# Vector-engine ordering around the shared activation buffer in the MoE expert loop

A Trainium2 kernel in raw Bass, reviewed for correctness before it was run.

## The reference

~~~python
import jax, jax.numpy as jnp
from jax import lax
import numpy as np
D_MODEL = 1024
BATCH = 1
SEQ = 256
DEPTH = 2
N_A_LAYERS = DEPTH // 2
N_B_LAYERS = DEPTH - N_A_LAYERS
N_DENSE = (DEPTH + 1) // 2
N_MOE = DEPTH // 2
DN_HEADS = 8
DN_DK = 128
DN_DV = 128
DN_CONV = 4
DN_CHUNK = 64
SW_Q_HEADS = 16
SW_KV_HEADS = 4
SW_HEAD_DIM = 64
SW_WINDOW = 128
SW_BLOCK = 128
D_FF = 2816
N_EXPERTS = 8
TOP_K = 2
D_EXPERT = 2816
DEEP_ALPHA = (2 * DEPTH) ** 0.25
DEEP_BETA = (8 * DEPTH) ** -0.25
LN_EPS = 1e-5
RMS_EPS = 1e-6
kernel_name = "yoco_deltanet_swa_sink_alibi_moe_deepnorm"
def layer_norm(x, g, b):
    xf = x.astype(jnp.float32)
    mu = jnp.mean(xf, axis=-1, keepdims=True)
    xc = xf - mu
    var = jnp.mean(xc * xc, axis=-1, keepdims=True)
    y = xc * lax.rsqrt(var + LN_EPS) * g.astype(jnp.float32) + b.astype(jnp.float32)
    return y.astype(x.dtype)
def l2_normalize(a):
    return a * lax.rsqrt(jnp.sum(a * a, axis=-1, keepdims=True) + RMS_EPS)
def causal_short_conv(x, w):
    K = w.shape[0]
    T = x.shape[1]
    xp = jnp.pad(x, ((0, 0), (K - 1, 0), (0, 0)))
    return sum(xp[:, i:i + T] * w[i] for i in range(K))
def gated_delta_chunked(q, k, v, g, beta):
    B_, T, H, dk = q.shape
    dv = v.shape[-1]
    C = DN_CHUNK
    N = T // C
    def chunks(a):
        a = a.reshape((B_, N, C, H) + a.shape[3:])
        return jnp.moveaxis(a, 3, 1)
    q, k, v, g, beta = chunks(q), chunks(k), chunks(v), chunks(g), chunks(beta)
    G = jnp.cumsum(g, axis=-1)
    idx = jnp.arange(C)
    incl = idx[:, None] >= idx[None, :]
    strict = idx[:, None] > idx[None, :]
    decay = jnp.exp(jnp.where(incl, G[..., :, None] - G[..., None, :], -jnp.inf))
    kb = k * beta[..., None]
    vb = v * beta[..., None]
    L = jnp.where(strict, jnp.einsum('bhncd,bhnsd->bhncs', kb, k) * decay, 0.0)
    eye = jnp.eye(C, dtype=q.dtype)
    rhs = jnp.concatenate([vb, kb * jnp.exp(G)[..., None]], axis=-1)
    sol = lax.linalg.triangular_solve(eye + L, rhs, left_side=True, lower=True,
                                      unit_diagonal=True)
    U = sol[..., :dv]
    W = sol[..., dv:]
    Aqk = jnp.einsum('bhncd,bhnsd->bhncs', q, k) * decay
    qg = q * jnp.exp(G)[..., None]
    kdec = k * jnp.exp(G[..., -1:] - G)[..., None]
    glast = jnp.exp(G[..., -1])
    xs = tuple(jnp.moveaxis(a, 2, 0) for a in (U, W, qg, Aqk, kdec, glast))
    def step(S, inp):
        u, w, qc, aqk, kd, gl = inp
        v_new = u - jnp.einsum('bhck,bhkv->bhcv', w, S)
        o = jnp.einsum('bhck,bhkv->bhcv', qc, S) + jnp.einsum('bhcs,bhsv->bhcv', aqk, v_new)
        S = S * gl[..., None, None] + jnp.einsum('bhck,bhcv->bhkv', kd, v_new)
        return S, o
    S0 = jnp.zeros((B_, H, dk, dv), q.dtype)
    _, o = lax.scan(step, S0, xs)
    return o.transpose(1, 0, 3, 2, 4).reshape(B_, T, H, dv)
def deltanet_mixer(x, w_in, conv_w, a_log, dt_bias, norm_w, w_out):
    B_, T, _ = x.shape
    H, dk, dv = DN_HEADS, DN_DK, DN_DV
    proj = x @ w_in
    n_qkv = 2 * H * dk + H * dv
    qkv = proj[..., :n_qkv]
    z = proj[..., n_qkv:n_qkv + H * dv]
    b_logit = proj[..., n_qkv + H * dv:n_qkv + H * dv + H]
    a_logit = proj[..., n_qkv + H * dv + H:]
    qkv = jax.nn.silu(causal_short_conv(qkv, conv_w)).astype(jnp.float32)
    q = qkv[..., :H * dk].reshape(B_, T, H, dk)
    k = qkv[..., H * dk:2 * H * dk].reshape(B_, T, H, dk)
    v = qkv[..., 2 * H * dk:].reshape(B_, T, H, dv)
    q = l2_normalize(q) * (dk ** -0.5)
    k = l2_normalize(k)
    beta = jax.nn.sigmoid(b_logit.astype(jnp.float32))
    g = -jnp.exp(a_log.astype(jnp.float32)) * jax.nn.softplus(
        a_logit.astype(jnp.float32) + dt_bias.astype(jnp.float32))
    o = gated_delta_chunked(q, k, v, g, beta)
    o = o * lax.rsqrt(jnp.mean(o * o, axis=-1, keepdims=True) + RMS_EPS) * norm_w.astype(jnp.float32)
    o = o * jax.nn.silu(z.reshape(B_, T, H, dv).astype(jnp.float32))
    return o.reshape(B_, T, H * dv).astype(x.dtype) @ w_out
def shared_kv(x, w_kv):
    B_, T, _ = x.shape
    kv = x @ w_kv
    n = SW_KV_HEADS * SW_HEAD_DIM
    k = kv[..., :n].reshape(B_, T, SW_KV_HEADS, SW_HEAD_DIM)
    v = kv[..., n:].reshape(B_, T, SW_KV_HEADS, SW_HEAD_DIM)
    return k, v
def alibi_slopes(n):
    return 2.0 ** (-8.0 * jnp.arange(1, n + 1, dtype=jnp.float32) / n)
def sliding_window_mixer(x, k_sh, v_sh, w_q, sinks, w_out):
    B_, T, _ = x.shape
    Hq, Hk, hd = SW_Q_HEADS, SW_KV_HEADS, SW_HEAD_DIM
    G = Hq // Hk
    W = SW_BLOCK
    nb = T // W
    q = (x @ w_q).astype(jnp.float32).reshape(B_, nb, W, Hk, G, hd) * (hd ** -0.5)
    def band(a):
        a = a.astype(jnp.float32)
        ap = jnp.pad(a, ((0, 0), (W, 0), (0, 0), (0, 0)))
        prev = ap[:, :T].reshape(B_, nb, W, Hk, hd)
        cur = a.reshape(B_, nb, W, Hk, hd)
        return jnp.concatenate([prev, cur], axis=2)
    kb, vb = band(k_sh), band(v_sh)
    s = jnp.einsum('bnqkgd,bnskd->bnkgqs', q, kb)
    qi = jnp.arange(W)
    sj = jnp.arange(2 * W)
    dist = qi[:, None] + W - sj[None, :]
    kpos = jnp.arange(nb)[:, None] * W - W + sj[None, :]
    valid = ((dist >= 0) & (dist < SW_WINDOW))[None] & (kpos >= 0)[:, None, :]
    slopes = alibi_slopes(Hq).reshape(Hk, G)
    s = s - slopes[:, :, None, None] * dist.astype(jnp.float32)
    s = jnp.where(valid[None, :, None, None], s, -jnp.inf)
    sink = sinks.astype(jnp.float32).reshape(Hk, G)[:, :, None, None]
    m = jnp.maximum(jnp.max(s, axis=-1, keepdims=True), sink)
    p = jnp.exp(s - m)
    p = p / (jnp.sum(p, axis=-1, keepdims=True) + jnp.exp(sink - m))
    o = jnp.einsum('bnkgqs,bnskd->bnqkgd', p, vb).reshape(B_, T, Hq * hd)
    return o.astype(x.dtype) @ w_out
def dense_swiglu(x, w_gu, w_down):
    h = x @ w_gu
    gate, up = h[..., :D_FF], h[..., D_FF:]
    return (jax.nn.silu(gate) * up) @ w_down
def moe_swiglu(x, w_router, w_gu, w_down):
    B_, T, D = x.shape
    xt = x.reshape(-1, D)
    logits = (xt @ w_router).astype(jnp.float32)
    top_v, top_i = lax.top_k(logits, TOP_K)
    top_w = jax.nn.softmax(top_v, axis=-1)
    gates = jnp.sum(jax.nn.one_hot(top_i, N_EXPERTS, dtype=jnp.float32) * top_w[..., None], axis=1)
    out = jnp.zeros_like(xt)
    for e in range(N_EXPERTS):
        h = xt @ w_gu[e]
        y = (jax.nn.silu(h[:, :D_EXPERT]) * h[:, D_EXPERT:]) @ w_down[e]
        out = out + gates[:, e:e + 1].astype(xt.dtype) * y
    return out.reshape(B_, T, D)
def setup_inputs(seed: int = 0) -> dict:
    key = jax.random.key(seed)
    ks = jax.random.split(key, 20)
    f32 = jnp.float32
    D = D_MODEL
    def nrm(k, shape, scale):
        return jax.random.normal(k, shape, f32) * scale
    dn_in_width = 2 * DN_HEADS * DN_DK + 2 * DN_HEADS * DN_DV + 2 * DN_HEADS
    dt = jnp.exp(jax.random.uniform(ks[3], (N_A_LAYERS, DN_HEADS), f32,
                                    math_log(1e-3), math_log(1e-1)))
    dt_bias = dt + jnp.log(-jnp.expm1(-dt))
    n_kv = SW_KV_HEADS * SW_HEAD_DIM
    w_k = nrm(ks[7], (D, n_kv), D ** -0.5)
    w_v = nrm(ks[8], (D, n_kv), D ** -0.5 * DEEP_BETA)
    return {
        "x": jax.random.normal(ks[0], (BATCH, SEQ, D), f32),
        "dn_w_in": nrm(ks[1], (N_A_LAYERS, D, dn_in_width), D ** -0.5),
        "dn_conv_w": nrm(ks[2], (N_A_LAYERS, DN_CONV, 2 * DN_HEADS * DN_DK + DN_HEADS * DN_DV), DN_CONV ** -0.5),
        "dn_a_log": jnp.log(jax.random.uniform(ks[4], (N_A_LAYERS, DN_HEADS), f32, 1.0, 16.0)),
        "dn_dt_bias": dt_bias,
        "dn_norm_w": 1.0 + nrm(ks[5], (N_A_LAYERS, DN_DV), 0.02),
        "dn_w_out": nrm(ks[6], (N_A_LAYERS, DN_HEADS * DN_DV, D), (DN_HEADS * DN_DV) ** -0.5 * DEEP_BETA),
        "w_kv_shared": jnp.concatenate([w_k, w_v], axis=1),
        "sw_w_q": nrm(ks[9], (N_B_LAYERS, D, SW_Q_HEADS * SW_HEAD_DIM), D ** -0.5),
        "sw_sinks": nrm(ks[10], (N_B_LAYERS, SW_Q_HEADS), 1.0),
        "sw_w_out": nrm(ks[11], (N_B_LAYERS, SW_Q_HEADS * SW_HEAD_DIM, D), (SW_Q_HEADS * SW_HEAD_DIM) ** -0.5 * DEEP_BETA),
        "ffn_w_gu": nrm(ks[12], (N_DENSE, D, 2 * D_FF), D ** -0.5),
        "ffn_w_down": nrm(ks[13], (N_DENSE, D_FF, D), D_FF ** -0.5 * DEEP_BETA),
        "moe_w_router": nrm(ks[14], (N_MOE, D, N_EXPERTS), D ** -0.5),
        "moe_w_gu": nrm(ks[15], (N_MOE, N_EXPERTS, D, 2 * D_EXPERT), D ** -0.5),
        "moe_w_down": nrm(ks[16], (N_MOE, N_EXPERTS, D_EXPERT, D), D_EXPERT ** -0.5 * DEEP_BETA),
        "ln_g": 1.0 + nrm(ks[17], (DEPTH, 2, D), 0.02),
        "ln_b": nrm(ks[18], (DEPTH, 2, D), 0.02),
    }
def math_log(v):
    return float(np.log(v))
def reference(x, dn_w_in, dn_conv_w, dn_a_log, dn_dt_bias, dn_norm_w, dn_w_out,
              w_kv_shared, sw_w_q, sw_sinks, sw_w_out, ffn_w_gu, ffn_w_down,
              moe_w_router, moe_w_gu, moe_w_down, ln_g, ln_b):
    k_sh, v_sh = None, None
    for layer in range(DEPTH):
        if layer < N_A_LAYERS:
            i = layer
            h = deltanet_mixer(x, dn_w_in[i], dn_conv_w[i], dn_a_log[i], dn_dt_bias[i],
                               dn_norm_w[i], dn_w_out[i])
        else:
            if layer == N_A_LAYERS:
                k_sh, v_sh = shared_kv(x, w_kv_shared)
            i = layer - N_A_LAYERS
            h = sliding_window_mixer(x, k_sh, v_sh, sw_w_q[i], sw_sinks[i], sw_w_out[i])
        x = layer_norm(DEEP_ALPHA * x + h, ln_g[layer, 0], ln_b[layer, 0])
        j = layer // 2
        if layer % 2 == 0:
            h = dense_swiglu(x, ffn_w_gu[j], ffn_w_down[j])
        else:
            h = moe_swiglu(x, moe_w_router[j], moe_w_gu[j], moe_w_down[j])
        x = layer_norm(DEEP_ALPHA * x + h, ln_g[layer, 1], ln_b[layer, 1])
    return x
_drawn_inputs = setup_inputs
def setup_inputs(seed=0):
    import zlib
    import numpy as np
    out = dict(_drawn_inputs(seed))
    spreads = {}
    factors = {'dn_norm_w': 8.0, 'sw_sinks': 4.658}
    for name, (base, spread) in spreads.items():
        noise = np.random.default_rng([zlib.crc32(name.encode()), seed]).standard_normal(out[name].shape)
        drawn = base * np.exp(spread * noise) if base else spread * noise
        out[name] = __import__('jax').numpy.asarray(drawn.astype(out[name].dtype))
    for name, factor in factors.items():
        out[name] = (out[name] * factor).astype(out[name].dtype)
    return out
~~~

## The kernel before

This version failed with a data race:

~~~text
RaceCondition: Single-core race (core 0)
WRITE(actE) without proper synchronization with prior op READ(actE) which is DVE instruction #466, but this WRITE is only synchronized with DVE instructions through #465.
Prior Instruction I-4522 : DVE StreamTranspose wait:S[act_here]>=1 out=[dt.float32@hE_set:[[2304, 128], [1, 1536]]] in=[dt.float32@actE_set:[[1536, 128], [1, 1536]]]  update:S[h_here]++1
Current Instruction I-4525 : DVE TensorTensor wait:S[silu_here]>=2 out=[dt.float32@actE_set:[[1536, 128], [192, 3], [1, 32], [32, 6]]] in=[dt.float32@sgE_set:[[1536, 128], [1, 576]], dt.float32@ps_set+768:[[4096, 128], [256, 3], [1, 192]]] op=AluOpType.mult  update:S[act_here]++1
~~~

Parts that the change does not touch are left out, as marked.

~~~python
from contextlib import ExitStack
import concourse.bass as bass
from concourse import mybir
ALU = mybir.AluOpType
ACT = mybir.ActivationFunctionType
AX = mybir.AxisListType
F32 = mybir.dt.float32
F32R = mybir.dt.float32r
U32 = mybir.dt.uint32
I32 = mybir.dt.int32
P = 128
BIG = 1.0e30
UNIT = 2048
RAW = 6
CUT = 3
AHEAD = 3
def trunk(nc, x_in, w_in, conv_w, a_log, dt_bias, norm_w, w_out, w_kv, w_q, sinks, w_o, w_gu, w_down,
          w_router, moe_gu, moe_down, ln_g, ln_b, out):
    _, T, D = x_in.shape
    NB = T // P
    KD = D // P
    H = a_log.shape[1]
    DK = P
    TAPS = conv_w.shape[1]
    QKV = conv_w.shape[2] // P
    HQ = sinks.shape[1]
    HKV = 4
    GQ = HQ // HKV
    HD = w_kv.shape[1] // (2 * HKV)
    FF = w_down.shape[1]
    FC = FF // 256
    E = w_router.shape[2]
    ALPHA = float(4 ** 0.25)
    assert (T, D, H, FF, E, NB) == (256, 1024, 8, 2816, 8, 2) and HD == 64
    U_QKV = 0
    U_Z = U_QKV + QKV // 2
    U_OUT = U_Z + 4
    U_GU = U_OUT + 4
    U_DOWN = U_GU + 2 * FC
    U_KV = U_DOWN + FC
    U_Q = U_KV + 2
    U_O = U_Q + 4
    U_MOE = U_O + 4
    WIDTHS = (D, D, FF - 2 * D)
    CHUNKS = len(WIDTHS)
    WIDE = 2 * D
    GU_E = KD * CHUNKS
    DOWN_FROM = [GU_E, GU_E + KD // 2, GU_E + KD]
    PER_E = GU_E + FC
    GROUPS = 3
    CAP = 32 * GROUPS
    LATE = -(-(T - CAP) // CAP)
    FAST = E * PER_E
    PER_IT = 2 * PER_E
    TURNS = E // 2
    RING = RAW + 2 * CUT + 1
    assert D == 1024 and FF % 256 == 0 and 0 < WIDTHS[2] <= D and WIDTHS[2] % P == 0 and LATE == 2
    ctx = ExitStack()
    with ctx:
        def sb(name, shape, dt=F32, where=None):
            return (where or ctx).enter_context(nc.sbuf_tensor(name, shape, dt))
        def sem(name):
            return ctx.enter_context(nc.semaphore(name))
# ... lines 64 to 81 left out
        ps = ctx.enter_context(nc.psum_tensor("ps", [P, 8, 512], F32))
        with ExitStack() as a:
            Dm = sb("Dm", [P, NB * H, P], where=a)
            DT = sb("DT", [P, NB * H, P], where=a)
# ... lines 86 to 107 left out
            G = sb("G", [P, NB, H], where=a)
# ... lines 109 to 221 left out
        oneh_here, row_here, xe_clear, dispatched = (sem(n) for n in ("oneh_here", "row_here", "xe_clear", "dispatched"))
        gathered, xg_turned, xg_spaced, xg_here = (sem(n) for n in ("gathered", "xg_turned", "xg_spaced", "xg_here"))
        silu_here, act_here, h_here = (sem(n) for n in ("silu_here", "act_here", "h_here"))
        ys_clear = sem("ys_clear")
        oneh7_here, onehT_mm, y_half, y7_act, y7_dve, spread, spread_added, late_added = (
# ... lines 227 to 244 left out
        Y_ZERO, LATE_ZERO = (E - 1) * CAP, E * LATE * CAP
        xe = nc.dram_tensor("xe", [E * (1 + LATE) * CAP, D], F32).ap()
        ys = nc.dram_tensor("ys", [Y_ZERO + 1, D], F32).ap()
        ys_late = nc.dram_tensor("ys_late", [LATE_ZERO + 1, D], F32).ap()
# ... lines 249 to 278 left out
        def turned_act(c, buf):
            n_ = GROUPS * WIDTHS[c] // 4
            return buf[:, 0:n_].rearrange("p (g t b) -> p g t b", g=GROUPS, b=32)
        def gate_up(narrow):
            if not narrow:
                return [ps[:, 3 * i:3 * i + 3, :].rearrange("p b n -> p (b n)").rearrange("p (g n) -> p g n", g=2 * GROUPS) for i in range(2)]
            flat = ps[:, 0:3, :].rearrange("p b n -> p (b n)")
# ... lines 286 to 526 left out
        Q_BANK = (0, 1)
        O_BANK = (6, 7, 2, 3)
        def scan_moves():
            vn = vb[:, 0, :, :], vb[:, 1, :, :]
            Wt = Dm[:, 0:H, :]
            S = Dm[:, H:2 * H, :]
# ... lines 533 to 535 left out
        def _(act):
# ... lines 537 to 775 left out
            xT_copy(3)
            def taken(s, narrow, n, it=None, p=0):
                act.wait_ge(unit_used, done(n, it, p))
                if narrow:
                    act.wait_ge(act_here, 2 * s + 1)
                gate = gate_up(narrow)[0]
                g_, n_ = (GROUPS, WIDTHS[2] // 4) if narrow else (2 * GROUPS, 256)
                act.activation(sgE[:, 0:g_ * n_].rearrange("p (g n) -> p g n", g=g_), gate, ACT.Silu).then_inc(silu_here, 1)
            def returned(n, free, counted, rows, it=None, p=0):
# ... lines 785 to 792 left out
            copy(xgT[:, :, 0:4, :].rearrange("p g t r -> p t g r"),
                 ps[:, 6, 0:4 * CAP].rearrange("p (t g r) -> p t g r", t=4, g=GROUPS)).then_inc(xg_here, 1)
            act.wait_ge(w2_arg, 1)
            act.activation(gw[:, :, 1:2], gw[:, :, 0:1], ACT.Exp).then_inc(w2_here, 1)
# ... lines 797 to 826 left out
        def _(dve):
# ... lines 828 to 1071 left out
            mean_square(3)
            gated(3)
            turn(1, (2, 3))
            for u in range(2):
                cut_lo(U_OUT + u + AHEAD)
            norm(0, 0, U_OUT + 3)
            turn(2)
            for u in range(2, 4):
                cut_lo(U_OUT + u + AHEAD)
            def ffn_rest(c):
                dve.wait_ge(ffn_hi, c + 1)
                s = slice(2 * c, 2 * c + 2)
                dve.tensor_tensor(hT_lo[:, s, :], hf[:, c % 2, :].rearrange("p (m t) -> p m t", m=2),
                                  hT_hi[:, s, :].bitcast(F32), ALU.subtract).then_inc(ffn_lo, 1)
            def add_part(c, t):
                dve.wait_ge(ffn_part, 2 * c + t + 1)
                if t == 0 and c >= 1:
                    dve.wait_ge(ffn_silu, c)
                if t == 1 and c >= 1:
                    dve.wait_ge(ffn_act, c)
                bank = 4 * (c % 2) + 2 * t
                dve.tensor_tensor(whole[:, t, :].rearrange("p (m t) -> p m t", m=2), ps[:, bank:bank + 2, 0:T],
                                  part[:, t, :].rearrange("p (m t) -> p m t", m=2), ALU.add).then_inc(ffn_sum, 1)
            for c in range(FC):
                cut_lo(U_GU + 2 * c + AHEAD)
                add_part(c, 0)
                if c >= 1:
                    ffn_rest(c - 1)
                cut_lo(U_GU + 2 * c + 1 + AHEAD)
                add_part(c, 1)
                dve.wait_ge(ffn_sum, 2 * c + 2)
                dve.wait_ge(ffn_silu, c + 1)
                if c >= 2:
                    dve.wait_ge(ffn_lo, c - 1)
                dve.tensor_tensor(hf[:, c % 2, :], whole[:, 1, :], sg[:, c % 2, :], ALU.mult).then_inc(ffn_act, 1)
            ffn_rest(FC - 1)
            for u in range(FC - 2):
                cut_lo(U_DOWN + u + AHEAD)
            norm(1, 4, U_DOWN + FC - 1)
            turn(3)
            for u in range(FC - 2, FC):
                cut_lo(U_DOWN + u + AHEAD)
            cut_lo(U_KV + AHEAD)
            used(U_KV)
            for m in range(2):
                dve.tensor_copy(kT2[0:64, 2 * m + 1, 0, :], ps[64:128, m, 0:T]).then_inc(kB_dve, 1)
                dve.tensor_copy(kT2[64:128, 2 * m + 1, 1, :], ps[64:128, m, 0:T]).then_inc(kB_dve, 1)
            cut_lo(U_KV + 1 + AHEAD)
            used(U_KV + 1)
            dve.tensor_copy(vB[:, :, :], ps[:, 6:8, 0:HKV * HD]).then_inc(vB_here, 1)
            dve.wait_ge(wsum_mm, 1)
            step(dve.tensor_reduce(wsum[:, :, :], ps[:, 2, 0:2 * KD * E].rearrange("p (i k e) -> p i e k", i=2, k=KD), AX.X, ALU.add))
            dve.tensor_scalar(wsum[:, 0, :], wsum[:, 0, :], 32.0, None, ALU.mult).then_inc(wsum_here, 1)
            dve.wait_ge(sink_here, 16)
            dve.wait_ge(consts, 4)
            def scores(gi):
                st = gi % 2
                dve.wait_ge(sc_mm, gi + 1)
                if gi >= 3:
                    dve.wait_ge(pt_mm, 3 * (gi - 2))
                for i in range(GQ):
                    slope = 2.0 ** (-8.0 * (GQ * gi + i + 1) / HQ)
                    dve.scalar_tensor_tensor(out=sS[:, gi % 3, i, 0:P], in0=dist[:, 0:P], scalar=-slope,
                                             in1=ps[:, 7, i * P:(i + 1) * P], op0=ALU.mult, op1=ALU.add)
                    last = dve.scalar_tensor_tensor(out=sS[:, gi % 3, i, P:3 * P], in0=dist[:, P:3 * P], scalar=-slope,
                                                    in1=ps[:, 2 + i % 2, (i // 2) * T:(i // 2) * T + T],
                                                    op0=ALU.mult, op1=ALU.add)
                last.then_inc(sc_bias, 1)
                dve.wait_ge(sc_bias, gi + 1)
                link(dve.tensor_reduce(smax[:, st, 0, :], sS[:, gi % 3, :, 0:P], AX.X, ALU.max))
                step(dve.tensor_reduce(smax[:, st, 1, :], sS[:, gi % 3, :, P:3 * P], AX.X, ALU.max))
                skb = sk[:, GQ * gi:GQ * gi + GQ].unsqueeze(1).to_broadcast([P, NB, GQ])
                step(dve.tensor_tensor(smax[:, st, :, :], smax[:, st, :, :], skb, ALU.max))
                link(dve.tensor_scalar(nmax[:, st, :, :], smax[:, st, :, :], -1.0, None, ALU.mult))
                dve.tensor_tensor(ske[:, st, :, :], skb, smax[:, st, :, :], ALU.subtract).then_inc(sc_max, 1)
            def probs(gi):
                st = gi % 2
                dve.wait_ge(sc_exp, gi + 1)
                step(dve.tensor_tensor(ssum[:, st, :, :], ssum[:, st, :, :], ske[:, st, :, :], ALU.add))
                step(dve.reciprocal(sinv[:, st, :, :], ssum[:, st, :, :]))
                dve.tensor_tensor(sS[:, gi % 3, :, 0:P], sS[:, gi % 3, :, 0:P], over(sinv[:, st, 0, :]), ALU.mult)
                dve.tensor_tensor(sS[:, gi % 3, :, P:3 * P], sS[:, gi % 3, :, P:3 * P], over(sinv[:, st, 1, :], 2 * P),
                                  ALU.mult).then_inc(sc_prob, 1)
            def attended(gi):
                dve.wait_ge(pv_hi, gi + 1)
                s = slice(2 * gi, 2 * gi + 2)
                dve.tensor_tensor(oT_lo[:, s, :], ps[:, 6, :].rearrange("p (k t) -> p k t", k=2),
                                  oT_hi[:, s, :].bitcast(F32), ALU.subtract).then_inc(pv_lo, 1)
            cut_lo(U_Q + 0 + AHEAD)
            scores(0)
            cut_lo(U_Q + 1 + AHEAD)
            scores(1)
            probs(0)
            cut_lo(U_Q + 2 + AHEAD)
            scores(2)
            probs(1)
            attended(0)
            scores(3)
            probs(2)
            attended(1)
            probs(3)
            attended(2)
            cut_lo(U_Q + 3 + AHEAD)
            cut_lo(U_O + 0 + AHEAD)
            attended(3)
            def turned_sum():
                dve.wait_ge(xe_clear, 16)
                dve.wait_ge(ys_clear, 32)
                dve.wait_ge(turned, 19)
                dve.tensor_copy(xT_part(xTf, 2), ps[:, 6, :].rearrange("p (k t) -> p k t", k=4)).then_inc(xT_dve, 1)
                dve.wait_ge(turned, 20)
            norm(2, 0, U_O + 3, risen=turned_sum)
            each = [P, NB, E]
            square = [P, NB * E, E]
            other = lgs[:, :, :].unsqueeze(2).to_broadcast([P, NB, E, E])
            own = lgs[:, :, :].unsqueeze(3).to_broadcast([P, NB, E, E])
            def by_block(t):
                return t.rearrange("p (b e) f -> p b e f", b=NB)
            dve.wait_ge(consts, 3)
            dve.wait_ge(wsum_here, 1)
            dve.wait_ge(lg_mm, 1)
            link(dve.tensor_copy(lgs[:, 0, :], ps[:, 0, 0:E]))
            dve.wait_ge(lg_mm, 2)
            step(dve.scalar_tensor_tensor(out=lgs[:, 1, :], in0=wsum[:, 0, :], scalar=lnmu32[:, 1:2], in1=ps[:, 1, 0:E],
                                          op0=ALU.mult, op1=ALU.add))
            step(dve.scalar_tensor_tensor(out=lgs[:, 1, :], in0=lgs[:, 1, :], scalar=lnrs[:, 1:2], in1=wsum[:, 1, :],
                                          op0=ALU.mult, op1=ALU.add))
            link(dve.tensor_tensor(by_block(tied[:, :, :]), other, own, ALU.is_equal))
            link(dve.tensor_tensor(by_block(beaten[:, :, 0:E]), other, own, ALU.is_gt))
            settle()
            step(dve.tensor_tensor(by_block(beaten[:, :, E:2 * E]), by_block(tied[:, :, :]),
                                   before[:, :, :].unsqueeze(1).to_broadcast([P, NB, E, E]), ALU.mult))
            step(dve.tensor_reduce(rank[:, :, :], by_block(beaten[:, :, :]), AX.X, ALU.add))
            dve.tensor_scalar(sel[:, :, :], rank[:, :, :], 2.0, None, ALU.is_lt).then_inc(sel_here, 1)
            dve.wait_ge(sel_here, 1)
            dve.wait_ge(pos_mm, 1)
            step(dve.tensor_tensor(place[:, :, :], ps[:, 5, 0:NB * E].rearrange("p (b e) -> p b e", b=NB), sel[:, :, :], ALU.mult))
            for b in range(NB):
                last = dve.tensor_scalar(oneh[:, b, :], iota[:, :], place[:, b, 0:1], None, ALU.is_equal)
            last.then_inc(oneh_here, 1)
            dve.wait_ge(xg_turned, 2)
            dve.tensor_copy(xgT[:, :, 4:8, :].rearrange("p g t r -> p t g r"),
                            ps[:, 7, 0:4 * CAP].rearrange("p (t g r) -> p t g r", t=4, g=GROUPS)).then_inc(xg_here, 1)
            def route():
                for i in range(2):
                    link(dve.tensor_scalar(pick[:, i, :, :], rank[:, :, :], float(i), None, ALU.is_equal))
                settle()
                for i in range(2):
                    link(dve.tensor_tensor(top[:, i, :, :], pick[:, i, :, :], lgs[:, :, :], ALU.mult))
                settle()
                for i in range(2):
                    link(dve.tensor_reduce(m12[:, i, :, :], top[:, i, :, :], AX.X, ALU.add))
                settle()
                dve.tensor_tensor(gw[:, :, 0:1], m12[:, 1, :, :], m12[:, 0, :, :], ALU.subtract).then_inc(w2_arg, 1)
            def route_rows():
                where = rowto[:, 0, :].rearrange("p (b e) -> p b e", b=NB)
                doubled = rowto[:, 1, :].rearrange("p (b e) -> p b e", b=NB)
                moved = rowto[:, 2, :].rearrange("p (b e) -> p b e", b=NB)
                rows = [rowno[:, i, :].rearrange("p (b e) -> p b e", b=NB) for i in range(3)]
                firsts = first_row[:, :].unsqueeze(1).to_broadcast(each)
                link(dve.tensor_tensor(where, place[:, :, :], firsts, ALU.add))
                link(dve.tensor_tensor(stored[:, 0, :, :], place[:, :, :], last_place[:, :].unsqueeze(1).to_broadcast(each), ALU.is_le))
                link(dve.tensor_scalar(stored[:, 1, :, :], place[:, :, :], float(CAP), None, ALU.is_gt))
                dve.wait_ge(pos_mm, 2)
                link(dve.tensor_reduce(cmax[:, :], ps[:, 4, 2 * E:3 * E], AX.X, ALU.max))
                settle()
                dve.tensor_copy(cint[:, :], cmax[:, :]).then_inc(route_here, 1)
                link(dve.tensor_tensor(doubled, where, firsts, ALU.add))
                link(dve.scalar_tensor_tensor(out=moved, in0=firsts, scalar=float(Y_ZERO + 1), in1=stored[:, 1, :, :],
                                              op0=ALU.add, op1=ALU.mult))
                link(dve.scalar_tensor_tensor(out=rows[1], in0=where, scalar=float(-Y_ZERO), in1=stored[:, 0, :, :],
                                              op0=ALU.add, op1=ALU.mult))
                settle()
                link(dve.tensor_tensor(rows[0], where, moved, ALU.add))
                link(dve.scalar_tensor_tensor(out=rows[2], in0=doubled, scalar=float(1 - CAP - LATE_ZERO), in1=stored[:, 1, :, :],
                                              op0=ALU.add, op1=ALU.mult))
            def route_sums():
                settle()
                step(dve.tensor_tensor(prow[:, :, :, :].rearrange("p (q i) b e -> p q i (b e)", i=2),
                                       pick[:, :, :, :].rearrange("p i b e -> p i (b e)").unsqueeze(1).to_broadcast([P, 3, 2, NB * E]),
                                       rowno[:, :, :].unsqueeze(2).to_broadcast([P, 3, 2, NB * E]), ALU.mult))
                step(dve.tensor_reduce(psum_row[:, :, :, :], prow[:, :, :, :], AX.X, ALU.add))
                for i, first in ((1, Y_ZERO), (2, LATE_ZERO)):
                    link(dve.tensor_scalar(psum_row[:, 2 * i:2 * i + 2, :, :], psum_row[:, 2 * i:2 * i + 2, :, :], float(first), None, ALU.add))
                settle()
                dve.tensor_copy(row[:, :, :, :], psum_row[:, :, :, :]).then_inc(row_here, 1)
            def route_last():
                for b in range(NB):
                    last = dve.tensor_scalar(oneh7[:, b, :, :], lane[:, :, :, :].rearrange("p g a r -> p g (a r)"),
                                             place[:, b, E - 1:E], None, ALU.is_equal)
                last.then_inc(oneh7_here, 1)
            def route_gates():
                dve.wait_ge(w2_here, 1)
                step(dve.tensor_scalar(gw[:, :, 2:3], gw[:, :, 1:2], 1.0, None, ALU.add))
                step(dve.reciprocal(gw[:, :, 2:3], gw[:, :, 2:3]))
                step(dve.tensor_tensor(gw[:, :, 3:4], gw[:, :, 1:2], gw[:, :, 2:3], ALU.mult))
                step(dve.tensor_tensor(gpair[:, :, :], pick[:, :, :, E - 1].rearrange("p i b -> p b i"), gw[:, :, 2:4], ALU.mult))
                link(dve.tensor_reduce(g7[:, :, :], gpair[:, :, :], AX.X, ALU.add))
            def turn_xg(s):
                dve.wait_ge(gathered, 64 * s)
                dve.tensor_copy(turned_act(0, actE).rearrange("p g t b -> p g b t"),
                                xg[:, :, :].rearrange("p g (b t) -> p g b t", t=KD)).then_inc(xg_spaced, 1)
                dve.wait_ge(xg_spaced, s)
                dve.transpose(xgT[:, :, :, :].rearrange("p g t r -> p (g t r)"), actE[:, 0:GROUPS * 256]).then_inc(xg_here, 1)
            def hidden(s, narrow, n, it=None, p=0):
                g_, n_ = (GROUPS, WIDTHS[2] // 4) if narrow else (2 * GROUPS, 256)
                k = 2 * s + (1 if narrow else 0)
                dve.wait_ge(unit_used, done(n, it, p))
                dve.wait_ge(silu_here, k + 1)
                dve.tensor_tensor(actE[:, 0:g_ * n_].rearrange("p (g t b) -> p g b t", g=g_, b=32),
                                  sgE[:, 0:g_ * n_].rearrange("p (g b t) -> p g b t", g=g_, b=32),
                                  gate_up(narrow)[1].rearrange("p g (b t) -> p g b t", b=32), ALU.mult).then_inc(act_here, 1)
                dve.wait_ge(act_here, k + 1)
                h = hE[:, 2, 0:g_ * n_] if narrow else hE[:, 0:2, :].rearrange("p c n -> p (c n)")
                dve.transpose(h, actE[:, 0:g_ * n_]).then_inc(h_here, 1)
            def add_picked(b, i):
                dve.wait_ge(picked_here[b], 32)
                dve.wait_ge(x_scaled, 1)
                step(dve.scalar_tensor_tensor(out=x[:, b, :], in0=picked[:, b, i, :], scalar=gw[:, b, 2 + i:3 + i],
                                              in1=x[:, b, :], op0=ALU.mult, op1=ALU.add))
            route()
            route_rows()
            route_sums()
            route_last()
            route_gates()
            for s in range(E):
                if s:
                    turn_xg(s)
                hidden(s, False, PER_E * s + 2 * KD - 1)
                hidden(s, True, PER_E * s + GU_E - 1)
            for b in range(NB):
                for i in range(2):
                    add_picked(b, i)
            full = dve.value_load(cint[0:1, 0:1], min_val=0, max_val=T)
            dve.wait_ge(y_there, 64 * (E - 1))
            dve.wait_ge(unit_used, done(FAST - 1))
            dve.tensor_copy(ysb[:, 2, :], ps[:, 7, 0:256]).then_inc(y7_dve, 1)
            def add_spread(b):
                dve.wait_ge(spread, b + 1)
                whole = x[:, b, :].rearrange("p (a n) -> p a n", a=4)
                link(dve.scalar_tensor_tensor(out=whole, in0=ps[:, 4 * b:4 * b + 4, 0:256], scalar=g7[:, b, :], in1=whole,
                                              op0=ALU.mult, op1=ALU.add, accum_out=lnsum[:, b:b + 1]))
                settle()
                dve.sem_inc(spread_added, 1)
            norm(3, None, None, add_spread)
            with dve.If(full > CAP):
                for p in range(LATE):
                    with dve.Fori(0, TURNS) as it:
                        for b in range(2):
                            s = late_pass(it, p, b)
                            turn_xg(s)
                            hidden(s, False, PER_E * b + 2 * KD - 1, it, p)
                            hidden(s, True, PER_E * b + GU_E - 1, it, p)
                for b in range(NB):
                    dve.wait_ge(picked_here[b], 64)
                    for i in range(2):
                        dve.scalar_tensor_tensor(out=x[:, b, :], in0=picked[:, b, i, :], scalar=gw[:, b, 2 + i:3 + i],
                                                 in1=x[:, b, :], op0=ALU.mult, op1=ALU.add,
                                                 accum_out=lnsum[:, b:b + 1]).then_inc(late_added, 1)
                        dve.wait_ge(late_added, 2 * b + i + 1)
                dve.wait_ge(out_done, 48)
                norm(4, None)
        @block.tensor
        def _(pe):
            def mm(dst, lhsT, rhs, start, stop):
                return pe.matmul(dst, lhsT, rhs, start=start, stop=stop)
            def ready(j):
                pe.wait_ge(lo_ready, j + 1)
            def turn(i, src, made=None, groups=range(4)):
                for s in groups:
                    if made is not None:
                        made(s)
                    for q in range(4):
                        last = pe.transpose(ps[:, 4 + s, q * P:(q + 1) * P], src(s // 2, 4 * (s % 2) + q), ident[:, :])
                    last.then_inc(turned, 1)
            def busy(n_, bank):
                for _ in range(n_):
                    mm(ps[:, bank, 0:P], ident[:, :], ident[:, :], True, True)
            def turn_x(i, norms):
                def made(s):
                    if s == 2:
                        busy(14, 0)
                    if s == 2:
                        pe.wait_ge(half_normed, norms)
                    elif s == 0 or s == 3:
                        pe.wait_ge(ln_done[s // 2], norms)
                turn(i, lambda b, k: x[:, b, k * P:(k + 1) * P], made)
            def turned_in(i):
                pe.wait_ge(turn_lo, 4 * i + 4)
            def to_channels(j, banks, turned_now=None, halves_of=range(2)):
                if j:
                    ready(j)
                w_hi = slot(hi, j).rearrange("p (k n) -> p k n", k=KD)
                w_lo = slot(lo, j).rearrange("p (k n) -> p k n", k=KD)
                for m in halves_of:
                    dst = banks[m]
                    c = slice(m * P, m * P + P)
                    for k in range(KD):
                        if j == 0 and m == 0 and k == 0:
                            pe.wait_ge(first_lo, 1)
                        if j == 0 and m == 0 and k == KD // 2:
                            ready(0)
                        if m == 0 and k % 4 == 0 and turned_now is not None:
                            pe.wait_ge(turn_lo, 4 * turned_now + 3 + k // 4)
                        mm(dst, w_hi[:, k, c], xT_hi[:, k, :], k == 0, False)
                        mm(dst, w_hi[:, k, c], xT_lo[:, k, :], False, False)
                        last = mm(dst, w_lo[:, k, c], xT_hi[:, k, :], False, k == KD - 1)
                if m:
                    last.then_inc(unit_used, 1)
            def to_tokens(units, k0, nk, first, final, dsts, a_hi, a_lo, norm_follows=False, need=None):
                width = dsts[0][0].shape[1]
                def last_block(b):
                    t = slice(b * P, b * P + P)
                    for i, dst in enumerate(dsts[b]):
                        for n_, j in enumerate(units):
                            w_hi = slot(hi, j).rearrange("p (k n) -> p k n", k=nk)
                            w_lo = slot(lo, j).rearrange("p (k n) -> p k n", k=nk)
                            for kk in range(nk):
                                k = k0 + n_ * nk + kk
                                for a, w, p in ((a_hi, w_hi, 0), (a_hi, w_lo, 1), (a_lo, w_hi, 2)):
                                    last = mm(dst, a[:, k, t], w[:, kk, i * width:(i + 1) * width], False,
                                              j == units[-1] and kk == nk - 1 and p == 2)
                            if i == len(dsts[b]) - 1:
                                last.then_inc(unit_used, 1)
                        if i == 0:
                            last.then_inc(block1_half, 1)
                for b in range(NB):
                    if norm_follows and b == NB - 1:
                        last_block(b)
                        break
                    t = slice(b * P, b * P + P)
                    for n_, j in enumerate(units):
                        if b == 0:
                            ready(j)
                            if need is not None:
                                need(n_)
                        w_hi = slot(hi, j).rearrange("p (k n) -> p k n", k=nk)
                        w_lo = slot(lo, j).rearrange("p (k n) -> p k n", k=nk)
                        for kk in range(nk):
                            k = k0 + n_ * nk + kk
                            begin = first and n_ == 0 and kk == 0
                            end = final and j == units[-1] and kk == nk - 1
                            for a, w, p in ((a_hi, w_hi, 0), (a_hi, w_lo, 1), (a_lo, w_hi, 2)):
                                for i, dst in enumerate(dsts[b]):
                                    last = mm(dst, a[:, k, t], w[:, kk, i * width:(i + 1) * width],
                                              begin and p == 0, end and p == 2)
                        if b == NB - 1:
                            last.then_inc(unit_used, 1)
                    if norm_follows and b == 0:
                        last.then_inc(block0_done, 1)
            def halves(bank):
                return [[ps[:, bank + 2 * b + i, :] for i in range(2)] for b in range(NB)]
            pe.wait_ge(consts, 1)
            busy(9, 0)
            turn(0, lambda b, k: x[:, b, k * P:(k + 1) * P],
                 lambda s: pe.wait_ge(x_here, 16 * NB) if s == 0 else None)
            pe.wait_ge(small_here, 16)
            pe.transpose(ps[:, 0, 0:TAPS * QKV], cw_rows[:, :], ident[0:TAPS * QKV, 0:TAPS * QKV]).then_inc(cw_turned, 1)
            busy(4, 1)
            turned_in(0)
            pe.wait_ge(cw_here, 1)
            def project(u):
                pe.wait_ge(conv_step, 6 * u + 6)
                to_channels(U_QKV + u, [ps[:, (2 * u + m) % 4, 0:T] for m in range(2)])
            def small_product(dst, w_hi, w_lo):
                for k in range(KD):
                    mm(dst, w_hi[:, k, :], xT_hi[:, k, :], k == 0, False)
                    mm(dst, w_hi[:, k, :], xT_lo[:, k, :], False, False)
                    last = mm(dst, w_lo[:, k, :], xT_hi[:, k, :], False, k == KD - 1)
                return last
            def turn_heads(tile0, signal, wait):
                for gr in range(4):
                    wait(gr)
                    for i in range(4):
                        last = pe.transpose(ps[:, 4 + gr, i * P:(i + 1) * P],
                                            conv[:, tile0 + 4 * (gr % 2) + i, P * (gr // 2):P * (gr // 2) + P], ident[:, :])
                    last.then_inc(signal, 1)
            pe.wait_ge(ab_cut, 2)
            small_product(ps[0:2 * H, 7, 0:T], wab_hi, wab_lo).then_inc(ab_mm, 1)
            busy(4, 1)
            project(0)
            project(1)
            pe.wait_ge(ab_here, 1)
            for b in range(NB):
                last = pe.transpose(ps[:, 7, 2 * H * b:2 * H * (b + 1)], abT[:, b * P:(b + 1) * P], ident[0:2 * H, 0:2 * H])
            last.then_inc(ab_mm, 1)
            for u in range(2, 6):
                project(u)
            pe.wait_ge(consts, 2)
            pe.wait_ge(g_dve, 3)
            for b in range(NB):
                mm(ps[:, 6, b * H:(b + 1) * H], tri_incl[:, :], g[:, b, :], True, True)
            mm(ps[:, 6, 2 * H:3 * H], ones[:, :], g[:, 0, :], True, True).then_inc(g_pe, 1)
            project(6)
            pe.wait_ge(g_dve, 4)
            for gr in range(4):
                for i in range(4):
                    last = mm(ps[:, 4 + gr, i * P:(i + 1) * P],
                              g[:, gr // 2, 4 * (gr % 2) + i:4 * (gr % 2) + i + 1].to_broadcast([P, P]),
                              tri_incl[:, :], True, True)
                last.then_inc(g_pe, 1)
            project(7)
            pe.wait_ge(silu_done, 4)
            pe.wait_ge(g_act, 7)
            turn_heads(0, q_turned, lambda gr: None)
            for u in range(8, 11):
                project(u)
            pe.wait_ge(silu_done, 8)
            turn_heads(H, kv_turned, lambda gr: pe.wait_ge(q_squared, gr + 1))
            project(11)
# ... lines 1482 to 1542 left out
            W_, S_ = Dm[:, 0:H, :], Dm[:, H:2 * H, :]
# ... lines 1544 to 1790 left out
            def expert(s, n0, y_clear, it=None, p=0):
                for l in range(PER_E):
                    n = n0 + l
                    w = ring(n)
                    if l < GU_E:
                        if l == 0:
                            pe.wait_ge(xg_here, s + 2)
                            if it is not None or s:
                                pe.wait_ge(act_here, 2 * s)
# ... lines 1800 to 1814 left out
                    if u == 0:
                        pe.wait_ge(h_here, 2 * s + (2 if c == CHUNKS - 1 else 1))
                    if l == GU_E:
                        pe.wait_ge(y_out, y_clear)
# ... lines 1819 to 1851 left out
_INS = ["x", "dn_w_in", "dn_conv_w", "dn_a_log", "dn_dt_bias", "dn_norm_w", "dn_w_out", "w_kv_shared", "sw_w_q",
        "sw_sinks", "sw_w_out", "ffn_w_gu", "ffn_w_down", "moe_w_router", "moe_w_gu", "moe_w_down", "ln_g", "ln_b"]
def kernel(**inputs):
# ... lines 1855 to 1859 left out
    for name in _INS:
        a = np.ascontiguousarray(inputs[name])
        arrays[f"in_{name}"] = a
        args.append(nc.dram_tensor(f"in_{name}", a.shape, mybir.dt.from_np(a.dtype), kind="ExternalInput").ap())
    args.append(nc.dram_tensor("out_0", inputs["x"].shape, F32, kind="ExternalOutput").ap())
# ... lines 1865 to 1867 left out
~~~

## The change

Each MoE expert uses one SBUF buffer, `actE`, three times on the Vector engine: for spacing out the gathered tokens, for the wide gate/up product and for the narrow one. A 32×32-block transpose reads the buffer after each use. The change makes every new write to `actE` wait for the completion count of the transpose that read it last. It uses the existing `h_here` and `xg_here` semaphores, in both the unrolled experts and the late passes.

~~~diff
--- before.py
+++ after.py
@@ -1268,8 +1268,9 @@
                 step(dve.tensor_tensor(gpair[:, :, :], pick[:, :, :, E - 1].rearrange("p i b -> p b i"), gw[:, :, 2:4], ALU.mult))
                 link(dve.tensor_reduce(g7[:, :, :], gpair[:, :, :], AX.X, ALU.add))
             def turn_xg(s):
                 dve.wait_ge(gathered, 64 * s)
+                dve.wait_ge(h_here, 2 * s)
                 dve.tensor_copy(turned_act(0, actE).rearrange("p g t b -> p g b t"),
                                 xg[:, :, :].rearrange("p g (b t) -> p g b t", t=KD)).then_inc(xg_spaced, 1)
                 dve.wait_ge(xg_spaced, s)
                 dve.transpose(xgT[:, :, :, :].rearrange("p g t r -> p (g t r)"), actE[:, 0:GROUPS * 256]).then_inc(xg_here, 1)
@@ -1277,8 +1278,12 @@
                 g_, n_ = (GROUPS, WIDTHS[2] // 4) if narrow else (2 * GROUPS, 256)
                 k = 2 * s + (1 if narrow else 0)
                 dve.wait_ge(unit_used, done(n, it, p))
                 dve.wait_ge(silu_here, k + 1)
+                if narrow:
+                    dve.wait_ge(h_here, k)
+                else:
+                    dve.wait_ge(xg_here, s + 2)
                 dve.tensor_tensor(actE[:, 0:g_ * n_].rearrange("p (g t b) -> p g b t", g=g_, b=32),
                                   sgE[:, 0:g_ * n_].rearrange("p (g b t) -> p g b t", g=g_, b=32),
                                   gate_up(narrow)[1].rearrange("p g (b t) -> p g b t", b=32), ALU.mult).then_inc(act_here, 1)
                 dve.wait_ge(act_here, k + 1)
~~~

## The check

The check is the build for the chip, then a run in the instruction-level simulator with its race detector on. The run must end, and the outputs must be finite and agree with the reference within bounds. The ways it can end:

A. it passes
B. a data race: two accesses to the same memory (SBUF, PSUM or DRAM) that nothing orders, a PSUM bank conflict among them
C. a semaphore race: a wait that different increments can meet, or an increment or clear that is not ordered with a wait and can change what the wait sees
D. deadlock or hang: instructions wait on each other for ever, whether the build finds the cycle, the simulator stops, or the run times out
E. NaN or inf turns up in an output or on the way
F. wrong values: finite, but they differ from the reference by more than the check allows
G. a read of memory that was never written or still holds another tile's data, or an access out of bounds
H. the build refuses the kernel: no space, an operand or instruction that the hardware rules do not allow, or a check of the builder such as low-precision accumulation
I. the chip stops the program with an error

## The review, before the run

**`actE`, the buffer in the report.** Only the Vector engine is shown touching it. Per expert s the order is: copy in `turn_xg` (s ≥ 1), transpose to `xgT`, wide product, transpose to `hE`, narrow product, transpose to `hE`. Each read-to-next-write edge needs its own wait.
- Wide transpose to narrow product: `h_here` reaches 2s+1 at the wide transpose. Narrow waits `dve.wait_ge(h_here, k)` with k = 2s+1. For s = 0 this is the reported pair, and it is now covered through #466.
- Narrow transpose to the next copy: `turn_xg(s)` waits `h_here` ≥ 2s, which is both transposes of each of experts 0..s-1. For s = 1 that is 2.
- `xgT` transpose to wide product: `xg_here` is 2 after the ScalarE and VectorE half copies for expert 0, then gains 1 per `turn_xg`. `dve.wait_ge(xg_here, s + 2)` therefore names exactly the transpose of expert s (3 for s = 1).
- Write to read: `xg_spaced` ≥ s and `act_here` ≥ k+1 already order these.

**Deadlock.** All `h_here` increments come from earlier Vector instructions. So do those of `xg_here` except ScalarE's one, which PE already needs in `pe.wait_ge(xg_here, s + 2)`. No new cycle appears. All increments up to each target are required, so no other increment can satisfy a wait early.

**`hE`.** PE reads it in the down units. The next wide transpose follows `unit_used` for unit PER_E·s+15, which PE reaches only after the down units of s-1. The same-engine overwrite is ordered by `h_here` ≥ 2s. PE's reads wait for 2s+1, or 2s+2 for the last chunk.

**`xgT`.** `turn_xg(s)` follows `hidden(s-1, True)`, which waited for unit GU_E-1 of s-1. All reads by that expert's gate/up units are finished. The first overwrite of the two half copies follows the wait for `xg_here` ≥ 2.

**`sgE`.** Narrow Silu waits `act_here` ≥ 2s+1. Wide Silu of s waits for PE units that PE began only after `act_here` ≥ 2s.

**PSUM.** Wide gate uses banks 0-2 and wide up uses banks 3-5. The reported operand `ps_set+768` shows narrow gate and up sharing banks 0-2. ScalarE and VectorE both read bank 1 in the narrow step, but the product waits `silu_here` ≥ k+1. PE refills for the next expert after `act_here` ≥ 2s. The PE wait before the narrow units is not shown, but the failed run passed that point for expert 0 without a report.

**Shapes.** Wide is 6·256 = 1536 and narrow is 3·192 = 576. The spaced tokens take 3·8·32 = 768. All fit `actE` (1536) and `hE` (2304). With t = 8, the block transpose puts channel 8p+t on partition p. The change alters no address or value.

**Late passes.** If `late_pass` numbers passes in sequence, as `act_here` and `xg_spaced` already require, the new targets scale the same way. With s up to 23 the largest `h_here` target is 47. Register-valued waits with the same s already exist on this engine.

**`ysb`.** The Vector write to slot 2 follows `y_there` ≥ 64·(E-1) and the last unit's `unit_used`, so earlier stores have landed.

**Least trust.** The earlier run stopped inside expert 0, so that report says nothing about the later code. The gather that refills `xg` (it should wait on `xg_spaced`), the `ysb` stores and the late branches of the other engines are not shown. Neither are the start flags in `expert`. Two 256-column groups share a PSUM bank there, and the Trainium skill's page on PSUM says a `first_mm` clears the written bits of the whole bank in the quadrants it writes. On the chip, by that page, a flag error would give wrong sums and no error. Nothing visible points to such an error.

Chances: A 0.71, B 0.11, C 0.01, D 0.03, E 0.01, F 0.08, G 0.02, H 0.02, I 0.01.

Forecast: A

## The result

The version passed the check. It also gave the right result on a Trainium2 chip.

## Why

The two runs differ by three waits, and the earlier one stopped on `actE`. Its report pairs a StreamTranspose waiting `act_here` ≥ 1 with a TensorTensor waiting `silu_here` ≥ 2. With k = 2s in the wide call and 2s+1 in the narrow one, these are the wide transpose and the narrow product of s = 0.

**Wide transpose, then narrow product.** The old waits reached only the wide product. The narrow Silu waits `act.wait_ge(act_here, 2 * s + 1)`, and the Vector engine had itself waited for `act_here`. Neither says that the transpose has finished reading `actE`. That fits a report that stops at #465 and finds #466 uncovered.

The new `dve.wait_ge(h_here, k)` asks for 2s+1, the count that this transpose brings. A target of k+1 would have been met only by the narrow transpose, which stands after the wait in the same program, so the engine would have waited for ever.

**Narrow transpose, then the next copy.** `dve.wait_ge(h_here, 2 * s)` in `turn_xg` covers both transposes of experts 0 to s-1: 2 for s = 1, 14 for s = 7. Before the change the copy in `turn_xg` waited only for `gathered`. Nothing printed ties that gather to the narrow transpose. A target of 2s-1 would not have covered that last read.

**Transpose to `xgT`, then wide product.** `dve.wait_ge(xg_here, s + 2)` names this transpose: two half copies for expert 0, then one increment per `turn_xg`. Another path already leads there. PE waits `pe.wait_ge(xg_here, s + 2)` at l = 0 and then works the units, and the product waits `unit_used` for unit PER_E·s + 15. So, as far as the printed lines show, this third wait repeats an order that PE carries; the `unit_used` increments of the expert units are in lines left out. A target of s+3 would have hung expert 0, since the third increment comes from `turn_xg(1)`, later in the same program.

**Write, then transpose.** The two products are ordered by `act_here` ≥ k+1 and the copy by `xg_spaced` ≥ s, as before.

**`hE` and `xgT` against PE.** Wide `hE` is rewritten after PE has finished gate/up units of the same expert, which follow the previous expert's down units. `xgT` is rewritten by `turn_xg(s)` after `hidden(s - 1, True, ...)` waited for unit GU_E-1 of expert s-1.

**Semaphores.** Every printed `h_here` increment is on the Vector engine, before the wait that needs it. Each target equals all increments made so far, so no later one can stand in. If `late_pass`, which is not shown, numbers the passes in sequence, s runs from 8 to 23 in the late branch, and the counts continue: 16 for the first late `turn_xg`, at most 47.

**Not settled.** The runs do not take the three waits one by one. The new code without only the `turn_xg` wait, or without only the `xg_here` wait, was not run. Nothing printed says whether `full > CAP` was true, so the late branch may have been built without being executed. The gather into `xg`, the `ysb` stores and the start flags are in lines left out; for them there is only the pass.

## On a chip

The simulator's pass did not by itself show that the chip's timing and results would agree, but this version also gave the right result on a Trainium2 chip, as the stated result says. The Trainium skill's page on VectorE perf modes reports that consecutive Vector instructions without a semaphore can give stale reads; it measures read-after-write, and the earlier version's write-after-read was not run on a chip as far as shown.

## The review in hindsight

The forecast was right. The deciding step was the list of the Vector engine's own read-to-next-write edges on `actE`, each with its target worked out: "`h_here` reaches 2s+1 at the wide transpose. Narrow waits `dve.wait_ge(h_here, k)` with k = 2s+1." It also looked past the reported pair to `turn_xg`, where the old code had no order that the printed lines show.

One claim is too strong: "Each read-to-next-write edge needs its own wait." The edge from the `xgT` transpose to the wide product already ran through PE, by `pe.wait_ge(xg_here, s + 2)` at l = 0 and then `unit_used`. The review quoted that PE wait under deadlock but did not use it as an ordering path. The slip does not touch the forecast, but it hides which of the three waits were needed.

The doubts it kept, about the gather, the stores and the start flags, concerned lines left out and were fairly priced.

## What to carry to other kernels

When a race report names one pair on a buffer that is reused several times per trip, list every read that is followed by a new write, also across the trip boundary, and find the semaphore that counts the completion of that read. A wait on the write before the read does not cover the read, even on the same engine: here the write was synchronized through #465 and the read was #466. Work out each target with the trip number, since a wait for one more than all the increments issued before it, on a semaphore that no other engine raises, can be met only by an instruction behind it.
